# A change to a kernel

A Trainium2 kernel in raw Bass. Each change is traced through the code before it is run; then its result is given, and at the end why.

## The inputs

From the reference program:

~~~python
D_MODEL = 1024
BATCH = 1
SEQ = 512
DEPTH = 2
CHUNK = 64
RMS_EPS = 1e-6
DN_WIDTH = D_MODEL // 2
DN_DHEAD = 128
DN_HEADS = DN_WIDTH // DN_DHEAD
DN_CONV = 4
SA_WIDTH = D_MODEL // 4
SA_DHEAD = 64
SA_HEADS = SA_WIDTH // SA_DHEAD
SA_DKV = SA_DHEAD
IDX_HEADS = 4
IDX_DHEAD = 64
IDX_TOPK_MAX = 256
Q_BLOCK = 128
HG_WIDTH = D_MODEL // 4
HG_DHEAD = 64
HG_HEADS = HG_WIDTH // HG_DHEAD
D_MIX = DN_WIDTH + SA_WIDTH + HG_WIDTH
D_FF = 2816
FFN_CONV = 3
SPLIT_SIZES = (DN_WIDTH, DN_WIDTH, DN_WIDTH, DN_WIDTH, DN_HEADS, DN_HEADS,
               SA_WIDTH, SA_DKV, SA_DKV, IDX_HEADS * IDX_DHEAD, IDX_DHEAD, IDX_HEADS,
               HG_WIDTH, HG_WIDTH, HG_WIDTH, HG_WIDTH)
D_IN = sum(SPLIT_SIZES)
SPLIT_POINTS = tuple(int(p) for p in np.cumsum(SPLIT_SIZES)[:-1])
HEAD_DIM = 64
LRU_WIDTH = D_MODEL // 2
LRU_BLOCKS = LRU_WIDTH // HEAD_DIM
SB_HEADS = D_MODEL // 256
FOX_HEADS = D_MODEL // 256
SB_WIDTH = SB_HEADS * HEAD_DIM
CONV_WIDTH = 4
LRU_C = 8.0
def setup_inputs(seed=0):
    out = dict(first_inputs(seed))
    for name, value in second_inputs(seed + 1).items():
        if name != "x":
            out[name + "_2"] = value
    return out
def setup_inputs(seed=0):
    import zlib
    import numpy as np
    out = dict(_drawn_inputs(seed))
    spreads = {}
    factors = {'hg_lb': 7.337,
     'hg_norm': 2.996,
     'b_fgate_2': 34.216,
     'conv_b_2': 2.889,
     'b_rgate_2': 57.214,
     'b_igate_2': 32.888,
     'g_qk_2': 3.513}
    for name, (base, spread) in spreads.items():
        noise = np.random.default_rng([zlib.crc32(name.encode()), seed]).standard_normal(out[name].shape)
        drawn = base * np.exp(spread * noise) if base else spread * noise
        out[name] = __import__('jax').numpy.asarray(drawn.astype(out[name].dtype))
    for name, factor in factors.items():
        out[name] = (out[name] * factor).astype(out[name].dtype)
    return out
~~~

## The kernel

This version passes the check below. Parts that the changes do not touch are left out, as marked.

~~~python
from contextlib import ExitStack, contextmanager
import concourse.bass as bass
from concourse import mybir
F32 = mybir.dt.float32
F32R = mybir.dt.float32r
I32 = mybir.dt.int32
ALU = mybir.AluOpType
ACT = mybir.ActivationFunctionType
AX = mybir.AxisListType.X
P = 128
T = 512
NT = T // P
D = 1024
KD = D // P
# ... lines 15 to 42 left out
ADA = 9 * D
ADA_W = 384
NA = ADA // ADA_W // 2
AJ = ADA_W // P
# ... lines 47 to 74 left out
B_TAP, B_DNC, B_DNN, B_HGN, B_LB = 0, 2 * NF, 2 * NF + 48, 2 * NF + 49, 2 * NF + 50
A2_G, A2_ADA = 0, 24
B2_CW, B2_CB, B2_BR, B2_BI, B2_LAM, B2_GM, B2_QK, B2_C = 0, 16, 20, 24, 28, 32, 40, 42
class Event:
    def __init__(self, nc, ctx, name):
        self.sem = ctx.enter_context(nc.semaphore(name))
        self.name = name
        self.seen = {}
    def restart(self, key):
        self.seen[key] = [0, 0]
    def next(self, eng, n=1):
        at = self.seen.setdefault(id(eng), [0, 0])
        at[1] += n
        eng.wait_ge(self.sem, at[0] + at[1])
    def ring(self, eng, depth):
        at = self.seen.setdefault(id(eng), [0, 0])
# ... lines 91 to 101 left out
def loop(eng, times, per):
    base = {}
    for e in per:
        at = e.seen.setdefault(id(eng), [0, 0])
        base[e] = at[0] + at[1]
    with eng.Fori(0, times) as i:
        for e, n in per.items():
            e.seen[id(eng)] = [i * n + base[e], 0]
        yield i
        for e, n in per.items():
            assert e.seen[id(eng)][1] == n, (e.name, e.seen[id(eng)][1], n)
    for e, n in per.items():
        e.seen[id(eng)] = [base[e] + times * n, 0]
def program(nc, a, out):
    ctx = ExitStack()
    with ctx:
        def sb(name, *shape, dt=F32):
            return ctx.enter_context(nc.sbuf_tensor(name, list(shape), dt))
        def ev(name):
            return Event(nc, ctx, name)
        ps = ctx.enter_context(nc.psum_tensor("ps", [P, 8, 512], F32))
        xT = sb("xT", P, KD, T)
        at_h = (nc.sbuf_base + 31) // 32 * 32
        hT = sb("hT", P, KD, T)
# ... lines 126 to 136 stand in the diff
        negtri = sb("negtri", P, P)
        negones = sb("negones", P, P)
        strict = sb("strict", P, P)
        causaladd = sb("causaladd", P, T)
        chunkadd = sb("chunkadd", P, P)
        reset = sb("reset", P, T)
        hsel = sb("hsel", P, 4, P)
        epsc = sb("epsc", P, 1)
# ... lines 145 to 150 stand in the diff
        tiny = sb("tiny", 4, 2, 8)
        head = sb("head", 4, 8)
        lbs = sb("lbs", P, 2, 2)
        lb = sb("lb", P, 3, 2)
# ... lines 155 to 161 left out
        at_a = (nc.sbuf_base + 31) // 32 * 32
        arena = sb("arena", P, AN)
        def rounded(name, at_, *shape):
            return nc.alloc_sbuf_tensor_at(name, [P, *shape], F32R, offset=at_a + 4 * at_)
# ... lines 166 to 290 left out
        PAST = (5, 6)
# ... lines 292 to 301 left out
        s_raw = ev("s_raw")
        s_turn = ev("s_turn")
        h_sum = ev("h_sum")
        h_hi = ev("h_hi")
        small_hi = ev("small_hi")
# ... lines 307 to 312 stand in the diff
        const_ready = ev("const_ready")
        rows_clear = ev("rows_clear")
        xt_done = ev("xt_done")
        xt_copied = ev("xt_copied")
        pt_done = ev("pt_done")
# ... lines 318 to 324 left out
        dve_order = ev("dve_order")
        act_order = ev("act_order")
        pool_order = ev("pool_order")
# ... lines 328 to 333 left out
        sq_used = ev("sq_used")
        std_done = ev("std_done")
        rec_done = ev("rec_done")
# ... lines 337 to 464 left out
        def _(sp):
# ... lines 466 to 468 left out
            def slot(halves, i=None):
# ... lines 470 to 475 left out
                for dst, src in halves(p):
                    sp.dma_start(dst, src).then_inc(w_loaded[p].sem, 16)
# ... lines 478 to 483 left out
            def ffn(up, down):
                with sp.Fori(0, NF // 2) as i:
                    for j in range(2):
                        slot(lambda p: [(wring[:, p, h, :, :],
                                         up[:, :, bass.ds(i * (2 * P) + (j * P + h * F), P)])
# ... lines 489 to 501 left out
            def at_layer(src, l):
                return src[bass.ds(l, 1)].rearrange("l p k f -> (l p) k f")
# ... lines 504 to 508 left out
            def rows(dst, src, part):
                sp.dma_start(dst, src).then_inc(p_loaded[part].sem, 16)
            def rows_1a(l, part):
                A = prow[:, 0, l, 0, :]
                fc = a["ffn_conv"][l].rearrange("t (j p) -> (t j) p", p=P)
                rows(A[A_TAP:A_G, :], fc[0:4 * NF, :], part)
                for n, key in enumerate(("g_mix_pre", "g_mix_post", "g_ffn_pre", "g_ffn_post")):
                    rows(A[A_G + 8 * n:A_G + 8 * n + 8, :], a[key][l].rearrange("(k p) -> k p", p=P), part)
            def rows_1b(l, part):
                B = prow[:, 0, l, 1, :]
                fc = a["ffn_conv"][l].rearrange("t (j p) -> (t j) p", p=P)
                rows(B[B_TAP:B_DNC, :], fc[4 * NF:6 * NF, :], part)
                rows(B[B_DNC:B_DNN, :], a["dn_conv"][l].rearrange("t (j p) -> (t j) p", p=P), part)
                rows(B[B_DNN:B_DNN + 1, :], a["dn_norm"][l:l + 1, :], part)
                for h in range(2):
                    rows(B[B_HGN:B_HGN + 1, 64 * h:64 * h + 64], a["hg_norm"][l:l + 1, :], part)
                rows(B[B_LB:B_LB + 4, :], a["hg_lb"].rearrange("l (j p) -> (l j) p", p=P), part)
                rows(tiny[:, l, 0:1], a["dn_a_log"][l].rearrange("(h o) -> h o", o=1), part)
                rows(tiny[:, l, 1:2], a["dn_dt_bias"][l].rearrange("(h o) -> h o", o=1), part)
                rows(tiny[:, l, 2:3], a["b_fgate_2"][l].rearrange("(h o) -> h o", o=1), part)
            def rows_2(l, part):
                A, B = prow[:, 1, l, 0, :], prow[:, 1, l, 1, :]
                rows(A[A2_G:A2_G + 24, :], a["g_norm_2"][l].rearrange("j (k p) -> (j k) p", p=P), part)
                rows(A[A2_ADA:A2_ADA + 72, :], a["b_ada_2"][l].rearrange("(k p) -> k p", p=P), part)
                rows(B[B2_CW:B2_CW + 16, :], a["conv_w_2"][l].rearrange("t (j p) -> (t j) p", p=P), part)
                for at_, key in ((B2_CB, "conv_b_2"), (B2_BR, "b_rgate_2"), (B2_BI, "b_igate_2"),
                                 (B2_LAM, "lru_lambda_2"), (B2_GM, "g_mix_out_2")):
                    n = 8 if at_ == B2_GM else 4
                    rows(B[at_:at_ + n, :], a[key][l].rearrange("(k p) -> k p", p=P), part)
                for h in range(2):
                    rows(B[B2_QK:B2_QK + 2, 64 * h:64 * h + 64], a["g_qk_2"][l], part)
                rows(B[B2_C:B2_C + 8, :], a["c_2"].rearrange("b (k p) -> (b k) p", p=P), part)
            rows_1a(0, 0)
            for l in range(DEPTH):
# ... lines 543 to 563 left out
                ffn(at_layer(up1, l), dn1[bass.ds(l, 1)].rearrange("l f d -> (l f) d"))
            for l in range(DEPTH):
                begin(l * (SLOTS_2 // 2) + DEPTH * SLOTS_1 // 2)
                up = [up2[bass.ds(l, 1), j].rearrange("l p k f -> (l p) k f") for j in range(2)]
                dn = [dn2[bass.ds(l, 1), j].rearrange("l f d -> (l f) d") for j in range(2)]
# ... lines 569 to 584 left out
        def _(g):
            for ap, v in ((prow[:], 0.0), (ident[:], 0.0), (ones[:], 1.0), (bdones[:], 0.0), (level[:], 0.0),
                          (negtri[:], -1.0), (negones[:], -1.0), (strict[:], 1.0), (causaladd[:], 0.0),
                          (chunkadd[:], 0.0), (reset[:], 1.0), (hsel[:], 0.0), (epsc[:], EPS), (stair[:], 0.0), (rstd[:], 1.0)):
                g.memset(ap, v).then_inc(rows_clear.sem, 1)
            rows_clear.next(g, 15)
            def select(v, op, fill, base, ch, pat):
                g.affine_select(out=v, in_=v, compare_op=op, fill=fill, base=base,
                                pattern=pat, channel_multiplier=ch).then_inc(pool_order.sem, 1)
                pool_order.next(g)
            def put(ap, v):
                g.memset(ap, v).then_inc(pool_order.sem, 1)
                pool_order.next(g)
# ... lines 598 to 603 stand in the diff
            pool_order.next(g)
            select(chunkmin[:], ALU.is_ge, 0.0, 0, -1, [[1, P]])
            g.tensor_scalar(chunkmin[:], chunkmin[:], -1.0, -NEG, ALU.add, ALU.mult).then_inc(pool_order.sem, 1)
            pool_order.next(g)
            for i, L in enumerate(LEVELS):
# ... lines 609 to 627 left out
            def conditioning(src, col):
                for n in range(NA * KD):
                    i, m = n_ada[0], n % KD
                    n_ada[0] += 1
                    if i >= 2:
                        g.wait_ge(ada_step.sem, i - 1)
                    at_ = n // KD * ADA_W
                    g.dma_start(wada[:, i % 2, :], src[:, m, bass.ds(col + at_, ADA_W)])\
                        .then_inc(ada_loaded[i % 2].sem, 16)
            def low_parts(o, lo, ks):
                for n, k in enumerate(ks):
                    g.wait_ge(o_hi.sem, n + 1)
                    g.tensor_tensor(lo[:, k, :], o[:, k, :], hh[:, k, :].bitcast(F32), ALU.subtract)\
                        .then_inc(o_lo.sem, 1)
            for l in range(DEPTH):
                for n in range(POOL_SPLITS):
                    p, h = (11 + n // 2) % 2, n % 2
                    if n == POOL_SPLITS - 2:
# ... lines 646 to 650 left out
                        for m in range(BY_POOL, HG_ITEMS):
                            L = LEVELS[m // 2]
                            x = hb[m % 2].rearrange("p (n c) -> p n c", c=2 * L)
                            g.wait_ge(hg_qk.sem, 2 * (m - 1))
                            g.tensor_tensor(he[m % 2].rearrange("p (n c) -> p n c", c=2 * L), x,
                                            x[:, :, L - 1:L].broadcast_to([P, T // (2 * L), 2 * L]), ALU.subtract)\
                                .then_inc(hg_sub.sem, 1)
                    g.wait_ge(w_hi.sem, l * TILES_1 + 21 + n)
                    g.tensor_tensor(wl[:, h, :, :], wring[:, p, h, :, :], wh[:, h, :, :].bitcast(F32), ALU.subtract)\
# ... lines 660 to 665 left out
            for l in range(DEPTH):
                g.dma_start(wsm[:, :, :], w2[bass.ds(l, 1)].rearrange("l p k f -> (l p) k f")[:, :, FXF:FXF + 4])\
# ... lines 668 to 670 left out
                for n, key in enumerate(("w_rgate_2", "w_igate_2")):
                    for o in range(2):
                        g.wait_ge(h_ready.sem, DEPTH * 2 * KD + l * 3 * KD + 2 * KD)
                        src = a[key][bass.ds(l, 1)].rearrange("l (j e) i o -> e i (l j) o", e=2)[o]
# ... lines 675 to 692 left out
                for n in range(2):
                    g.wait_ge(w_hi.sem, DEPTH * TILES_1 + l * TILES_2 + 3 * NF + 21 + n)
                    g.tensor_tensor(wl[:, n, :, :], wring[:, 0, n, :, :], wh[:, n, :, :].bitcast(F32), ALU.subtract)\
# ... lines 696 to 702 left out
        def _(s):
            link = Order(s, act_order)
            n_sq = [0]
            n_norm = [0]
            place = [0, 0, 0]
            n_split = [0]
            mm_done.seen[id(s)] = [0, 1]
            def begin(turns):
                for x in in_mixers:
                    x.restart(id(s))
# ... lines 713 to 726 left out
            def raw(dst, b, tiles_behind):
                at_ = mm_done.seen[id(s)]
                s.wait_ge(mm_done.sem, at_[0] + at_[1] - tiles_behind)
                s.activation(dst, ps[:, b, :], ACT.Copy).then_inc(v_raw.sem, 1)
                s.drain().then_inc(mm_free.sem, 1)
            def parts(shift=None):
                for k in range(KD):
# ... lines 734 to 736 left out
                    else:
                        s.activation(hh[:, k, :], sq[:, k % 4, :], ACT.Identity, bias=shift(k))\
# ... lines 739 to 744 left out
                if layer:
                    s.wait_ge(mixers_clear.sem, layer)
            def square(src):
                if n_sq[0] >= 4:
# ... lines 749 to 766 stand in the diff
                if k >= 4:
                    s.wait_ge(sq_used.sem, n_sq[0] + k - 3)
                s.activation(sq[:, sum_slot(k), :], src, ACT.Square).then_inc(sq_ready.sem, 1)
                if k == KD - 1:
                    n_sq[0] += KD
            def wide_norm(srcs, before=None, summed=False):
                for k, src in enumerate(srcs):
                    if before:
                        before(k)
                    if summed:
                        sum_square(k, src)
                    else:
                        square(src)
                s.wait_ge(sq_used.sem, n_sq[0])
                s.activation(std[0:NT, 0:P], ps[0:NT, 7, 0:P], ACT.Sqrt, bias=epsc[0:NT, 0:1], scale=1.0 / D)\
                    .then_inc(nr_std.sem, 1)
            def row_root(b, N, cols, n):
                s.wait_ge(sq_used.sem, n_sq[0])
                link(s.activation(std[0:N, 0:cols], ps[0:N, b, 0:cols], ACT.Ln, bias=epsc[0:N, 0:1], scale=1.0 / n))
                s.activation(rstd[0:N, 0:cols], std[0:N, 0:cols], ACT.Exp, scale=-0.5).then_inc(nr_done.sem, 1)
            def softmax(lgb, prb, mxb, smb, pTb, beside=None):
                def exp(i):
# ... lines 789 to 792 left out
                    s.activation(prb[:, i % 4, 0:K], lgb[:, i % 4, 0:K], ACT.Exp, scale=-1.0,
                                 bias=mxb[:, i % 4:i % 4 + 1], accum_out=smb[:, i % 4, 0:1])\
# ... lines 795 to 809 left out
            def up_weight(i, j, h):
                at_ = P + B_TAP + h * NF + j
                return par[:, :, :].rearrange("p a b -> p (a b)")[:, bass.ds(i * 2 + at_, 1)]
            def ffn(func, conv_first, after=None):
                s.preload_act_table(func)
                def tap(i, j, h):
                    if conv_first:
                        act_ready.ring(s, 2) if h == 0 else None
                        s.activation(conv[:, h, j, :], ps[:, 2 * j + h, :], ACT.Copy, scale=up_weight(i, j, h))\
# ... lines 819 to 831 left out
                per = {mm_done: 4, act_ready: 2}
                if conv_first:
                    per[act_in] = 2
                pairs(0, None)
                with loop(s, NF // 2 - 2, per) as i:
# ... lines 837 to 845 left out
            def gates_softplus(dst, tmp, bias):
                link(s.activation(tmp[0:4, :], dst[0:4, :], ACT.Abs))
                link(s.activation(tmp[0:4, :], tmp[0:4, :], ACT.Exp, scale=-1.0))
            s.preload_act_table_set("sqrt_and_others")
            s.wait_ge(rows_clear.sem, 15)
            for n in range(NT):
                if n % 2 == 0:
                    s.wait_ge(x_loaded[n // 2].sem, 16)
                link(s.activation(hT[:, 2 * n:2 * n + 2, :].rearrange("p a b -> p (a b)"), xs[:, n, :], ACT.Square,
                                  accum_out=std[:, n:n + 1]))
            s.activation(std[:, NT:2 * NT], std[:, 0:NT], ACT.Sqrt, bias=epsc[:, 0:1], scale=1.0 / D)\
                .then_inc(nr_std.sem, 1)
            for l in range(DEPTH):
# ... lines 859 to 881 left out
                def tap(j):
                    if j >= 2:
                        s.wait_ge(silu_done.sem, j - 1)
                    s.activation(cbuf[:, j % 2, :], ps[:, j % 4, :], ACT.Copy,
                                 scale=par[:, 1, B_DNC + 36 + j:B_DNC + 37 + j]).then_inc(conv_tap.sem, 1)
# ... lines 887 to 917 left out
                s.wait_ge(sq_used.sem, n_sq[0])
                s.activation(std[0:32, 0:P], ps[0:32, 7, 0:P], ACT.Sqrt, bias=epsc[0:32, 0:1])\
                    .then_inc(std_done.sem, 1)
# ... lines 921 to 929 left out
                s.activation(gtmp[0:4, :], gtmp[0:4, :], ACT.Ln, bias=1.0).then_inc(g_soft.sem, 1)
# ... lines 931 to 937 left out
                for q in range(2):
                    s.activation(hk[q], hk_in[q], ACT.Copy, scale=lb[:, 1, q:q + 1]).then_inc(act_order.sem, 1)
# ... lines 940 to 942 left out
                def decay(m):
# ... lines 944 to 947 left out
                    s.activation(he[m % 2], he[m % 2], ACT.Exp, scale=-1.0).then_inc(hg_exp.sem, 1)
                def parted(m):
# ... lines 950 to 957 left out
                    dst = qm[m % 2].rearrange("p (n h c) -> p n h c", h=2, c=c)
                    for h in range(2):
                        s.activation(dst[:, :, h, :], src.rearrange("p (n c) -> p n c", c=c), ACT.Copy,
                                     scale=bdones[:, 64 * h:64 * h + 1]).then_inc(hg_ke.sem, 1)
# ... lines 962 to 970 left out
                def uw(h, *keys):
                    for key in keys:
                        s.wait_ge(dn_p.sem, dn_count(*key))
                        src = ps[:, dn_bank(*key), :]
                        if key[0] == "U":
                            dst = dnT[:, 8 + key[1], :]
                        else:
                            dst = dnT[:, 4 + 2 * key[1]:6 + 2 * key[1], :]\
                                .rearrange("p h (n e c) -> p h n e c", n=NT, e=2)[:, :, :, key[2], :]
                            src = src.rearrange("p (h n c) -> p h n c", h=2, n=NT)
                        s.activation(dst, src, ACT.Copy).then_inc(dn_a.sem, 1)
# ... lines 982 to 1014 left out
                def deviation(N, cols, n):
                    s.wait_ge(sq_used.sem, n_sq[0])
                    s.wait_ge(rec_done.sem, n_norm[0])
                    n_norm[0] += 1
                    s.activation(std[0:N, 0:cols], ps[0:N, 7, 0:cols], ACT.Sqrt, bias=epsc[0:N, 0:1], scale=1.0 / n)\
                        .then_inc(std_done.sem, 1)
# ... lines 1021 to 1053 left out
            for l in range(DEPTH):
# ... lines 1055 to 1064 left out
                def down_square(d):
                    if d == 1:
                        link(s.activation(hgw[:, 0:4], par[:, 1, B2_LAM:B2_LAM + 4], ACT.Abs))
                        s.activation(hgw[:, 4:8], hgw[:, 0:4], ACT.Exp, scale=-1.0).then_inc(g_abs.sem, 1)
# ... lines 1069 to 1079 left out
                def gate(j):
# ... lines 1081 to 1087 left out
                    s.activation(lr_t[j], lr_t[j], ACT.Tanh, scale=hgw[:, 12 + j:13 + j]).then_inc(lr_tanh.sem, 1)
                for n in range(3, 21):
# ... lines 1090 to 1092 left out
                    if n == 4:
# ... lines 1094 to 1096 left out
                        s.activation(ftmp[0:4, :], ftmp[0:4, :], ACT.Ln, bias=1.0).then_inc(ff_ln.sem, 1)
# ... lines 1098 to 1104 left out
                    if n == 17:
                        for j in range(4):
                            lr_rec.next(s)
                            s.activation(lr_t[j], lr_t[j], ACT.Sqrt).then_inc(lr_root.sem, 1)
# ... lines 1109 to 1184 left out
        def _(pe):
# ... lines 1186 to 1188 left out
            n_sq = [0]
            n_norm = [0]
# ... lines 1191 to 1265 left out
            def norm_part(k, n, lhsT=None):
                sq_ready.next(pe)
                if k == 0 and n_norm[0]:
                    pe.wait_ge(std_done.sem, n_norm[0])
                pe.matmul(ps[:, 7, :], ones[:, 0:P] if lhsT is None else lhsT, sq[:, n_sq[0] % 4, :],
                          start=k == 0, stop=k == n - 1).then_inc(sq_used.sem, 1)
                n_sq[0] += 1
                if k == n - 1:
                    n_norm[0] += 1
            def norm(n, lhsT=None):
                for k in range(n):
                    norm_part(k, n, lhsT)
            def row_norms(n):
                for m in range(n):
                    stair_part(m, n)
                n_norm[0] += 1
            def stair_part(m, n):
                R = NT * n
                sq_ready.next(pe)
                if m == 0 and n_norm[0]:
                    pe.wait_ge(std_done.sem, n_norm[0])
                for t in range(NT):
                    j = NT * m + t
                    i = pe.matmul(ps[0:R, 7, 0:P], stair[:, 31 - j:31 - j + R],
                                  sq[:, n_sq[0] % 4, t * P:(t + 1) * P], start=j == 0, stop=j == R - 1)
                i.then_inc(sq_used.sem, 1)
                n_sq[0] += 1
            def row_casts(first, last):
                pe.wait_ge(rec_done.sem, n_norm[0])
                for m in range(first, last):
                    bc_used.ring(pe, 3)
                    for t in range(NT):
                        j = NT * m + t
                        i = pe.matmul(ps[:, 1 + m % 3, t * P:(t + 1) * P], ident[:, j:j + 1].broadcast_to([P, P]),
                                      rstd[:, 0:P], start=True, stop=True)
# ... lines 1301 to 1337 left out
            def row_part(b, k, n):
                sq_ready.next(pe)
                if k == 0 and n_norm[0]:
                    pe.wait_ge(std_done.sem, n_norm[0])
                for t in range(NT):
                    m = pe.matmul(ps[0:NT, b, 0:P], stair[:, 31 - t:31 - t + NT],
                                  sq[:, n_sq[0] % 4, t * P:(t + 1) * P],
                                  start=k == 0 and t == 0, stop=k == n - 1 and t == NT - 1)
                m.then_inc(sq_used.sem, 1)
                n_sq[0] += 1
            def total_parts(b):
                pe.wait_ge(sq_used.sem, n_sq[0] + KD - 2)
                if n_norm[0]:
                    pe.wait_ge(std_done.sem, n_norm[0])
                for j, slot in enumerate((0, sum_slot(KD - 1))):
# ... lines 1353 to 1357 left out
                    m.then_inc(sq_used.sem, 1)
                n_sq[0] += KD
# ... lines 1360 to 1367 left out
                row_cast(6)
            def row_cast(b):
                nr_done.next(pe)
                for t in range(NT):
                    m = pe.matmul(ps[:, b, t * P:(t + 1) * P], ident[:, t:t + 1].broadcast_to([P, P]),
# ... lines 1373 to 1382 stand in the diff
                    for k in ks:
                        m = pe.transpose(ps[:, 4 + n, k % 4 * P:(k % 4 + 1) * P], xT[:, k, n * P:(n + 1) * P], ident[:])
                    if ks[-1] % 4 == 3:
                        m.then_inc(out_tr.sem, 1)
            def ffn(ada=False, squares=True, last=False):
                first_tiles()
                for j in range(2):
# ... lines 1390 to 1396 stand in the diff
                        if ada and j == 1:
                            conditioned(i)
                place[1] += NF
                for n in range(NF):
                    w = parts_ready()
# ... lines 1402 to 1422 left out
                    if ada and n == 1:
                        conditioned(NA - 2)
                    if ada and n == 12:
                        conditioned(NA - 1)
# ... lines 1427 to 1447 left out
            for n in range(NT):
                m = pe.matmul(ps[:, 6, n * P:(n + 1) * P], rstd[:, n:n + 1].broadcast_to([P, P]), ident[:],
# ... lines 1450 to 1453 left out
            for l in range(DEPTH):
# ... lines 1455 to 1499 left out
                n_norm[0] += 1
# ... lines 1501 to 1504 left out
                pe.wait_ge(mm_free.sem, mm_free.seen[id(pe)][0] + mm_free.seen[id(pe)][1] + 2)
                def beside(i):
                    m = i // 2
                    if i % 2 and m < 8:
                        if m == 0:
                            pe.wait_ge(v_copied.sem, 1)
                            pe.wait_ge(rec_done.sem, n_norm[0])
# ... lines 1512 to 1712 left out
                pe.wait_ge(rec_done.sem, n_norm[0])
# ... lines 1714 to 1719 left out
                def sums(q):
# ... lines 1721 to 1725 left out
                    i.then_inc(sq_used.sem, 1)
# ... lines 1727 to 1744 left out
                pe.wait_ge(rec_done.sem, n_norm[0])
# ... lines 1746 to 1755 left out
            for l in range(DEPTH):
# ... lines 1757 to 1762 left out
                def column_sums(m):
                    sq_ready.next(pe)
                    if m == 0:
                        pe.wait_ge(std_done.sem, n_norm[0])
# ... lines 1767 to 1770 left out
                    i.then_inc(sq_used.sem, 1)
# ... lines 1772 to 1817 left out
                def scores(h):
                    q = h // 2
                    if h == 0:
                        at = mm_free.seen[id(pe)]
# ... lines 1822 to 1825 left out
                    for b in range(NT):
                        N = T - b * P
                        pe.matmul(ps[:, b, 0:N], sbk[:, h, b * P:(b + 1) * P], sbq[:, q, b * P:T],
                                  start=True, stop=True).then_inc(sb_z.sem, 1)
                def past(m):
                    h, b = m // NT, m % NT
                    N, q, at = T - b * P, h // 2, PAST[m % 2]
# ... lines 1833 to 1838 left out
                    pe.matmul(ps[:, at, 0:N], sbk[:, h, b * P:(b + 1) * P], sbq[:, q, b * P:T], start=True, stop=False)
                    for j in range(b, NT):
                        i = pe.matmul(ps[:, at, (j - b) * P:N], negtri[:] if j == b else negones[:],
                                      Ls[h % 2][:, j, 0:T - j * P], start=False, stop=j == NT - 1)
                    i.then_inc(sb_p.sem, 1)
                def breaks(m):
                    h, b = m // NT, m % NT
                    N, r = T - b * P, 64 * (h % 2)
# ... lines 1847 to 1851 left out
                    pe.matmul(ps[r:r + 64, 7, b * P:T], vtok[:, b, h * 64:h * 64 + 64], wsb[:, b, 0:N],
# ... lines 1853 to 1895 left out
        def _(v):
            link = Order(v, dve_order)
            mm_done.seen[id(v)] = [0, 1]
            def begin(first_bank):
                for x in in_mixers:
                    x.restart(id(v))
# ... lines 1902 to 1910 left out
            n_sq = [0]
            half = [0, 0]
            def split(whole=False):
# ... lines 1914 to 1917 left out
                v.tensor_tensor(wl[:, w, :, :], wring[:, p, h, :, :], wh[:, w, :, :].bitcast(F32), ALU.subtract)\
# ... lines 1919 to 1921 left out
                    half[:] = [1 - p, 0]
                else:
                    half[1] = 1
            def filled(n=1):
# ... lines 1926 to 1936 stand in the diff
                rec_done.next(v)
            def factors(m):
                bc_done.next(v)
                return ps[:, 1 + m % 3, :]
            def sum_add(k):
                v.wait_ge(sq_ready.sem, n_sq[0] + k + 1)
                if k > 1:
                    v.wait_ge(sq_used.sem, n_sq[0] + k - 1)
                v.tensor_tensor(sq[:, 0, :], sq[:, 0, :], sq[:, sum_slot(k), :], ALU.add).then_inc(sq_used.sem, 1)
                if k == KD - 2:
                    n_sq[0] += KD
            def wide_root(splits=0, columns=False):
                v.drain()
                nr_std.next(v)
                if columns:
                    v.reciprocal(rstd[:, 0:NT], std[:, NT:2 * NT]).then_inc(nr_done.sem, 1)
                else:
                    v.reciprocal(rstd[0:NT, 0:P], std[0:NT, 0:P]).then_inc(nr_done.sem, 1)
# ... lines 1955 to 1957 left out
            def pre_norm(g, shift=None, splits=0, columns=False):
                wide_root(splits, columns)
                def low(k):
                    h_hi.next(v)
                    if shift is None:
                        i = v.tensor_tensor(hl[:, k, :], sq[:, k % 4, :], hh[:, k, :].bitcast(F32), ALU.subtract)
                    else:
                        i = v.scalar_tensor_tensor(hl[:, k, :], sq[:, k % 4, :], shift(k), hh[:, k, :].bitcast(F32),
                                                   ALU.add, ALU.subtract)
# ... lines 1967 to 1974 left out
            def post_norm(y, g, splits=0):
                wide_root(splits)
                for k in range(KD + 1):
                    if k < KD:
                        v.scalar_tensor_tensor(y[:, k, :], y[:, k, :], g(k), ps[:, 6, :], ALU.mult, ALU.mult)\
                            .then_inc(dve_order.sem, 1)
                    if k:
                        dve_order.next(v)
# ... lines 1983 to 1985 left out
            def last_low_parts(o, lo):
                for k in (6, 7):
                    v.wait_ge(o_hi.sem, k + 1)
                    v.tensor_tensor(lo[:, k, :], o[:, k, :], hh[:, k, :].bitcast(F32), ALU.subtract)
                v.drain().then_inc(mix_ready.sem, 1)
            def taps(dst, b, w, n, bias=None):
                if bias is None:
                    link(v.tensor_scalar(dst, ps[:, b, :], w(n - 1), None, ALU.mult))
                else:
                    link(v.tensor_scalar(dst, ps[:, b, :], w(n - 1), bias, ALU.mult, ALU.add))
                for s_ in range(1, n):
                    i = v.scalar_tensor_tensor(dst[:, s_:T], ps[:, b, 0:T - s_], w(n - 1 - s_), dst[:, s_:T],
# ... lines 1998 to 2003 left out
            def softmax(lgb, prb, mxb, smb, mask, dst, beside=None):
# ... lines 2005 to 2012 left out
                def scale(i):
                    K = (i // 4 + 1) * P
                    at_exp.next(v)
                    link(v.reciprocal(smb[:, i % 4, 1:2], smb[:, i % 4, 0:1]))
                    v.tensor_scalar(prb[:, i % 4, 0:K], prb[:, i % 4, 0:K], smb[:, i % 4, 1:2], None, ALU.mult)\
                        .then_inc(at_norm.sem, 1)
                def take_out(i):
# ... lines 2020 to 2022 left out
                    v.tensor_copy(dst[r:r + 64, h // 2, t * P:(t + 1) * P], ps[r:r + 64, b, 0:P])\
                        .then_inc(at_out.sem, 1)
                for i in range(20):
                    if i < 16:
                        top(i)
                    if 1 <= i < 17:
                        scale(i - 1)
# ... lines 2030 to 2033 left out
            def conditioning():
# ... lines 2035 to 2038 left out
                ada_step.ring(v, 1)
                if k == 0:
                    i = v.tensor_scalar(ada_sum[:, :], wada[:, 0, :], cact[:, 0:1], None, ALU.mult)
                else:
                    if k == KD - 1:
                        ada_used.ring(v, 1)
# ... lines 2045 to 2050 stand in the diff
                    o = A_TAP + 2 * NF * s_ + h * NF + j
                    return par[:, :, :].rearrange("p a b -> p (a b)")[:, bass.ds(i * 2 + o, 1)]
                def later(i, j, h):
                    act_tap.next(v)
                    b, dst = filled(), conv[:, h, j, :]
                    link(v.scalar_tensor_tensor(dst[:, 1:T], ps[:, b, 0:T - 1], w(i, j, h, 1), dst[:, 1:T],
                                                ALU.mult, ALU.add))
                    v.scalar_tensor_tensor(dst[:, 2:T], ps[:, b, 0:T - 2], w(i, j, h, 0), dst[:, 2:T],
                                           ALU.mult, ALU.add)
                    free()
                def parted(i, j):
                    k = bass.ds(i * (2 * T) + j * T, T)
                    link(v.tensor_copy(ah[:, k], conv[:, 0, j, :]))
                    v.tensor_tensor(al[:, k], conv[:, 0, j, :], ah[:, k].bitcast(F32), ALU.subtract)\
# ... lines 2065 to 2069 left out
                def pairs(i, before=None, last=False):
                    for j in range(2):
                        if conv_first:
# ... lines 2073 to 2077 left out
                            if j or before is not None:
                                product(i if j else before, 1 - j)
# ... lines 2080 to 2091 left out
                            split(whole=last and j == 1)
                            beside()
                            parted(i, j)
                            beside()
                per = {mm_done: 4, w_hi: 4, dve_order: 4, act_gelu: 2}
# ... lines 2097 to 2102 stand in the diff
                    pairs(i + 1, i)
                if ada:
                    n_ada[0] += KD * (NF // 2 - 3)
                pairs(NF // 2 - 1, NF // 2 - 2, True)
                if conv_first:
                    product(NF // 2 - 1, 1)
                v.drain()
                for n in range(NF):
# ... lines 2111 to 2119 left out
                                v.wait_ge(out_tr.sem, m + 1)
                                v.tensor_copy(result[:, m, 0:HALF], ps[:, 4 + m, :]).then_inc(out_cp.sem, 1)
                    if n + 2 < NF:
                        split(whole=True)
                    if 2 <= n < 2 + KD:
# ... lines 2125 to 2131 stand in the diff
            v.tensor_copy(par[:, 0, :], pall[:, 0, 0, 0, :]).then_inc(pt_copied.sem, 1)
            for i in range(2 * NT):
                n, o = i // 2, i % 2
                v.wait_ge(xt_done.sem, i + 1)
                v.tensor_copy(xT[:, 4 * o:4 * o + 4, n * P:(n + 1) * P],
# ... lines 2137 to 2143 left out
            def rest_of_rows():
# ... lines 2145 to 2153 left out
                for o in range(2):
                    v.tensor_tensor(hgw[:, 4 + 2 * o:6 + 2 * o], hgw[:, 2 * o:2 * o + 2], hgw[:, 12:14], ALU.subtract)
                v.drain().then_inc(pt_copied.sem, 1)
            def bounds():
                v.wait_ge(c_act.sem, 2)
                link(v.tensor_tensor(hgw[:, 12:14], hgw[:, 8:10], hgw[:, 10:12], ALU.add))
                link(v.reciprocal(hgw[:, 12:14], hgw[:, 12:14]))
# ... lines 2161 to 2164 left out
                v.tensor_tensor(lbs[:, 0, :], hgw[:, 4:6], hgw[:, 4:6], ALU.subtract)
                v.tensor_tensor(lbs[:, 1, :], hgw[:, 14:16], hgw[:, 4:6], ALU.subtract)
                v.drain()
                lower_bounds(0)
            for l in range(DEPTH):
# ... lines 2170 to 2240 left out
                for j in range(12):
                    conv_tap.next(v)
                    b, dst = filled(), cbuf[:, j % 2, :]
# ... lines 2244 to 2263 left out
                def turned(b, dst):
                    v_turn.next(v)
                    v.tensor_copy(dst, ps[:, b, :].rearrange("p (n c) -> p n c", n=NT)).then_inc(v_copied.sem, 1)
# ... lines 2267 to 2300 left out
                def exponent(m):
                    if m >= BY_POOL:
                        return
                    L = LEVELS[m // 2]
# ... lines 2305 to 2318 left out
                def selected(m):
# ... lines 2320 to 2322 left out
                    if m < HG_ITEMS:
                        i, q = m // 2, m % 2
                        L, src = LEVELS[i], ps[:, GRAM[q], :]
                        dst = Ah[q].rearrange("p n (h b o c) -> p (n h) b o c", h=2, o=2, c=L)
# ... lines 2327 to 2392 left out
                for i in range(1, 6):
# ... lines 2394 to 2398 left out
                    for p in range(2):
# ... lines 2400 to 2402 left out
                        v.tensor_tensor(pair(Rm, p), pair(Rm, p), src, ALU.subtract).then_inc(dn_v.sem, 1)
# ... lines 2404 to 2432 left out
                for c in range(NC):
                    r, n, par_ = C * (c % 2), c // 2, c % 2
                    for g_ in range(2):
                        rc_ws.next(v)
                        v.tensor_tensor(u[r:r + C, par_, 2 * g_:2 * g_ + 2, :],
                                        dnT[r:r + C, 8 + 2 * g_:10 + 2 * g_, n * P:(n + 1) * P],
                                        ps[r:r + C, 1 + g_, 0:2 * P].rearrange("p (h c) -> p h c", h=2),
                                        ALU.subtract).then_inc(rc_u.sem, 1)
# ... lines 2441 to 2498 left out
                v.reciprocal(rstd[:, 0:16], std[:, 0:16]).then_inc(rec_done.sem, 1)
# ... lines 2500 to 2526 left out
            for l in range(DEPTH):
# ... lines 2528 to 2582 left out
                def recurrence():
                    for j in range(4):
# ... lines 2585 to 2587 left out
                        v.reciprocal(lr_a[j], lr_a[j]).then_inc(lr_rec.sem, 1)
                        yield
                        lr_sig.next(v)
                        v.tensor_tensor(lr_i[j], lr_i[j], uT[:, j, :], ALU.mult).then_inc(dve_order.sem, 1)
                        yield
                        dve_order.next(v)
                    for j in range(4):
# ... lines 2595 to 2598 left out
                        v.tensor_tensor(lr_t[j], lr_t[j], lr_i[j], ALU.mult).then_inc(dve_order.sem, 1)
# ... lines 2600 to 2613 left out
                def fx_norm(m):
                    dst, src = fxq if m < 2 else fxk, fxraw[:, m, :]
# ... lines 2616 to 2671 left out
                def raw(h, b):
                    N = T - b * P
                    sb_sp.next(v)
                    v.scalar_tensor_tensor(Ls[h % 2][:, b, 0:N], ps[:, b, 0:N], 0.0, sbt[:, b, 0:N], ALU.max, ALU.add)                        .then_inc(sb_used.sem, 1)
# ... lines 2676 to 2678 left out
                def least(m):
                    N = T - m % NT * P
# ... lines 2681 to 2683 left out
                    v.tensor_scalar(wsb[:, m % NT, 0:N], ps[:, PAST[m % 2], 0:N], 0.0, None, ALU.min)                        .then_inc(sb_min.sem, 1)
# ... lines 2685 to 2790 left out
~~~

## The check

Each version is built for the chip and then run in the instruction-level simulator with its race detector on. The run must end, and the outputs must be finite and agree with the reference within bounds. A version can fail by a data race, a semaphore race, a deadlock, NaN or inf, wrong values, a read of memory that it has not written, or a refusal by the build. The simulator fills memory that was never written with NaN and refuses most reads of bytes that still belong to an earlier tile. The race detector takes semaphore waits and drains, with what follows from them, as order. Queue order serves between TensorE's matmuls and transposes, except in the row-tile case below; on another engine it does not order a compute instruction's write after an earlier compute instruction's read, whatever the distance. It also counts as data races, when nothing orders them, two engines on one PSUM bank and 32-partition quadrant, reads included; two matmuls from different row tiles of one tiling mode into one bank and quadrant; and two Pool instructions in which different Q7 cores both read or both write the same 16 partitions, the cores being counted from each operand's start partition. A wait on an engine's compute instruction covers its earlier compute instructions. Most reads of SBUF or PSUM bytes last written under another tensor's name are refused, padding included.

## Change 1, to the kernel above

~~~diff
--- before.py
+++ after.py
@@ -126,11 +126,12 @@
         hh = nc.alloc_sbuf_tensor_at("hh", [P, KD, T], F32R, offset=at_h)
         wring = sb("wring", P, 2, 2, 8, P)
         sq = sb("sq", P, 4, T)
-        std = sb("std", P, T)
-        rstd = sb("rstd", P, T)
+        std = sb("std", P, P)
+        rstd = sb("rstd", P, P)
         ident = sb("ident", P, P)
         stair = sb("stair", P, 63)
         ones = sb("ones", P, 512)
+        ones_r = sb("ones_r", P, 2, dt=F32R)
         bdones = sb("bdones", P, P)
         chunkmin = sb("chunkmin", P, P)
         level = sb("level", P, 6, P)
@@ -145,6 +146,8 @@
         wada = sb("wada", P, 2, ADA_W)
         ada_sum = sb("ada_sum", P, ADA_W)
         ada_out = sb("ada_out", P, ADA_W)
+        ada_hi = sb("ada_hi", P, ADA_W, dt=F32R)
+        ada_lo = sb("ada_lo", P, ADA_W, dt=F32R)
         mods = sb("mods", P, 2, ADA // P)
         pall = sb("pall", P, 2, 2, 2, P)
         par = sb("par", P, 2, P)
@@ -307,6 +310,7 @@
         ada_loaded = [ev("ada_loaded0"), ev("ada_loaded1")]
         ada_step = ev("ada_step")
         ada_used = ev("ada_used")
+        ada_parts = ev("ada_parts")
         small_lo = ev("small_lo")
         x_loaded = [ev("x_loaded0"), ev("x_loaded1")]
         p_loaded = [ev("p_first"), ev("p_second"), ev("p_rest")]
@@ -598,6 +602,8 @@
             select(ident[:], ALU.not_equal, 1.0, 0, 1, [[-1, P]])
             g.sem_inc(const_ready.sem, 1)
             put(stair[:, 31:32], 1.0)
+            g.tensor_copy(ones_r[:, :], ones[:, 0:2]).then_inc(pool_order.sem, 1)
+            pool_order.next(g)
             for h in range(2):
                 put(bdones[64 * h:64 * h + 64, 64 * h:64 * h + 64], 1.0)
             g.tensor_copy(chunkmin[:], bdones[:]).then_inc(pool_order.sem, 1)
@@ -749,18 +755,6 @@
                     s.wait_ge(sq_used.sem, n_sq[0] - 3)
                 s.activation(sq[:, n_sq[0] % 4, :], src, ACT.Square).then_inc(sq_ready.sem, 1)
                 n_sq[0] += 1
-            def norm(srcs, n, before=None, rows=False):
-                for k, src in enumerate(srcs):
-                    if before:
-                        before(k)
-                    square(src)
-                s.wait_ge(sq_used.sem, n_sq[0])
-                if n_norm[0]:
-                    s.wait_ge(rec_done.sem, n_norm[0])
-                n_norm[0] += 1
-                R, N = (NT * len(srcs), P) if rows else (P, T)
-                s.activation(std[0:R, 0:N], ps[0:R, 7, 0:N], ACT.Sqrt, bias=epsc[0:R, 0:1], scale=1.0 / n)\
-                    .then_inc(std_done.sem, 1)
             def sum_square(k, src):
                 if k == 0:
                     s.wait_ge(sq_used.sem, n_sq[0])
@@ -1373,10 +1367,11 @@
                                   rstd[:, 0:P], start=True, stop=True)
                 m.then_inc(nr_cast.sem, 1)
             def conditioned(n):
-                ada_step.next(pe, KD)
+                ada_parts.next(pe)
                 for j in range(AJ):
-                    m = pe.matmul(ps[:, 5, bass.ds(n * AJ + j, 1)], ada_out[:, j * P:(j + 1) * P], ones[:, 0:1],
-                                  start=True, stop=True)
+                    col = ps[:, 5, bass.ds(n * (2 * AJ) + 2 * j, 2)]
+                    pe.matmul(col, ada_hi[:, j * P:(j + 1) * P], ones_r[:, 0:2], start=True, stop=False)
+                    m = pe.matmul(col, ada_lo[:, j * P:(j + 1) * P], ones_r[:, 0:2], start=False, stop=True)
                 m.then_inc(ada_used.sem, 1)
             def out_part(ks):
                 for n in range(NT):
@@ -1390,7 +1385,7 @@
                     tile()
                 per = {mm_free: 4, w_lo: 4}
                 if ada:
-                    per[ada_step] = KD
+                    per[ada_parts] = 1
                 with loop(pe, NF // 2 - 1, per) as i:
                     for j in range(4):
                         tile()
@@ -1926,11 +1921,6 @@
                 mm_done.next(v, n)
                 n_mm[0] += n
                 return (n_mm[0] - 1) % 4
-            def root():
-                v.drain()
-                std_done.next(v)
-                v.reciprocal(rstd[:, :], std[:, :]).then_inc(rec_done.sem, 1)
-                rec_done.next(v)
             def row_roots(n):
                 std_done.next(v)
                 v.reciprocal(rstd[0:NT * n, 0:P], std[0:NT * n, 0:P]).then_inc(rec_done.sem, 1)
@@ -2045,6 +2035,12 @@
                     i = v.scalar_tensor_tensor((ada_out if k == KD - 1 else ada_sum)[:, :], wada[:, k % 2, :],
                                                cact[:, k:k + 1], ada_sum[:, :], ALU.mult, ALU.add)
                 i.then_inc(ada_step.sem, 1)
+                if k == KD - 1:
+                    done = ada_step.seen[id(v)]
+                    v.wait_ge(ada_step.sem, done[0] + done[1])
+                    link(v.tensor_copy(ada_hi[:, :], ada_out[:, :]))
+                    v.tensor_tensor(ada_lo[:, :], ada_out[:, :], ada_hi[:, :].bitcast(F32), ALU.subtract)\
+                        .then_inc(ada_parts.sem, 1)
             def ffn(dst, evicted, conv_first=False, ada=False, squares=True, last=False):
                 beside = conditioning if ada else lambda: None
                 def w(i, j, h, s_):
@@ -2097,6 +2093,7 @@
                 if conv_first:
                     per[act_tap], per[dve_order] = 4, 8
                 if ada:
+                    per[dve_order] += 1
                     per.update({ada_loaded[0]: 4 * 16, ada_loaded[1]: 4 * 16, ada_step: KD, ada_used: 1})
                 pairs(0)
                 with loop(v, NF // 2 - 2, per) as i:
@@ -2125,7 +2122,7 @@
                         beside()
                     if ada and n == 18:
                         v.wait_ge(ada_used.sem, n_ada[0] // KD)
-                        v.tensor_copy(dst, ps[:, 5, 0:AJ * NA])
+                        v.tensor_copy(dst, ps[:, 5, 0:2 * AJ * NA:2])
                 mm_done.seen[id(v)][1] += NF
             v.wait_ge(pt_done.sem, 1)
             link(v.tensor_copy(pall[:, 0, 0, 0, :], ps[:, 4, 0:P]))
~~~

### Trace

1. Inventory.
- SBUF: `std` and `rstd` go from [128,512] to [128,128] F32. New are `ones_r` [128,2] F32R and `ada_hi`, `ada_lo` [128,384] F32R.
- Semaphores: new `ada_parts`.
- Pool: one `tensor_copy` from `ones` to `ones_r`, counted on `pool_order`.
- ACT: `norm` removed. DVE: `root` removed.
- PE: `conditioned` waits `ada_parts` instead of eight `ada_step`, and issues two matmuls per j into two columns of bank 5. Its loop table changes from `ada_step: KD` to `ada_parts: 1`.
- DVE: `conditioning` gains a self wait, a linked copy and a subtract. The loop table gains one `dve_order`. The readout of bank 5 becomes `0:2 * AJ * NA:2`.

2. Space. `std` and `rstd` give back 2 × 384 × 4 = 3072 bytes per partition. `ada_hi` and `ada_lo` take 2 × 384 × 4 = 3072. `ones_r` adds 8 bytes, perhaps padded to 32. The growth is at most tens of bytes, and the total cannot be formed because `AN` and other tensors are left out. The arena's start is recomputed from `nc.sbuf_base` rounded to 32, so `rounded` offsets follow it.

3. Does any use of `std` or `rstd` reach past column 127? Printed uses include `std[0:NT, 0:P]`, `std[0:32, 0:P]`, `std[:, NT:2 * NT]`, `rstd[:, 0:16]`, `rstd[:, 0:P]`, `rstd[:, n:n + 1]` and `rstd[0:NT * n, 0:P]`, all within 128. `row_root` and `deviation` take `cols`, whose callers are left out. The only printed uses at width 512, the memset of `rstd` aside, were in `norm` with N = T and in `root`, both removed. The memset `(rstd[:], 1.0)` covers the smaller tensor whole.

4. Which waits went with the removed blocks? `norm` held `s.wait_ge(rec_done.sem, n_norm[0])` and the increment of `std_done`; `root` held `std_done.next(v)` and the increment of `rec_done`. No printed line calls ACT's `norm` or DVE's `root`; the PE's own `norm` is a different closure. A call in an unprinted line would be a name error, and none is shown. The counters `n_sq` and `n_norm` remain defined and are used by `square` and `deviation`.

5. `ones_r`: who orders its write before the PE reads it? `const_ready` is incremented before the copy, so that increment does not cover it. The copy is followed by `pool_order.next(g)`, so Pool cannot go on until it completes. Only later does Pool reach `conditioning(src, col)`, whose `g.dma_start(wada...)` increments `ada_loaded`. DVE multiplies `wada` after that load, then increments `ada_parts`, and `ada_parts.next(pe)` precedes the matmul. The chain is copy, Pool wait, DMA, DVE, PE, and it orders the write. The source `ones` is covered by `rows_clear.next(g, 15)`: the list of memsets has fifteen entries. The new increment and its `next` are paired, so later `pool_order` targets shift together.

6. DVE chain at k = 7. `ada_step.ring(v, 1)` is called once per k, and `ada_step: KD` in the loop table says it advances the count by one each time. After it the count names the instruction about to be issued: for the first group, k = 7 is number 8. The new `v.wait_ge(ada_step.sem, done[0] + done[1])` comes after `i.then_inc(ada_step.sem, 1)`, so it waits for 8, which that very instruction supplies. No cycle is possible, and `ada_out` has landed before the copy. The body of `ring` is partly left out, but the loop's assertion fixes its advance. In a loop trip the base is `i * 8 + base`, an expression of the kind `next` also waits on.

7. `link(v.tensor_copy(ada_hi, ada_out))` orders `ada_hi` before the subtract that reads it through `bitcast(F32)`. The Trainium skill warns, on its VectorE page, that the DRAIN after every DVE op does not make a same-engine read-after-write safe; the two semaphore waits answer that. Both inputs of the subtract start at partition 0, so their quadrants agree. The outputs are F32R from F32, the form already used for `wl`.

8. Write-after-read on the three buffers. For group n ≥ 1, `ada_used.ring(v, 1)` at k = 7 waits for the PE's n earlier `ada_used` increments, before `ada_out` is rewritten. Group n−1's `ada_used` follows its matmuls, which waited on `ada_parts`, carried by the subtract. So the subtract's reads of `ada_out` and `ada_hi`, and the PE's reads of `ada_hi` and `ada_lo`, all finish first. `ada_sum` and `wada` keep `ada_step` as before.

9. Loop counts. NF = 2816/128 = 22 and NA = 9216/384/2 = 12. PE loop: NF//2 − 1 = 10 trips with `conditioned(i)` for n = 0..9, then 10 and 11, so 12 waits on `ada_parts`. DVE: eight `ada_step` per trip means one k = 7 per trip, hence one more link, and `per[dve_order] += 1` gives 5, or 9 with `conv_first`, since the increment stands after that assignment. The assertion balances if `link` advances once, as its use elsewhere indicates.
   Could a pending `dve_order` increment be open when `beside()` runs, so that the link waits one short? The printed neighbours `later` and `parted` link at once; lines 2080 to 2091 are left out.

10. Could PE and DVE block each other? PE needs `ada_parts` n+1; DVE needs `ada_used` n for that group. Previously the PE waited for the k = 7 increment, which came two instructions earlier on the same queue. Nothing between them waits on the PE, so no new cycle arises.

11. PSUM bank 5. Column index is 6n + 2j: first 0, 2, 4; n = 5 gives 30, 32, 34; last n = 11, j = 2 gives 70 and 71. That is 72 fp32 columns, 288 bytes, inside 2 KiB. For each pair of columns, `start=True` writes, then `start=False` adds. The PSUM page says a first matmul clears bits over the whole bank and quadrants but not data; the add follows directly on the same queue with its columns' bits set, and earlier columns are already complete. The moving operand is two equal ones, so both columns hold the same sum.

12. Readout: `0:72:2` yields 36 elements at 6n + 2j, in the order 3n + j, matching the former `0:36` and `dst`. It waits for `ada_used` equal to `n_ada[0] // KD`, so all matmuls are done. The next ffn's first `conditioned` follows an `ada_parts` issued after this copy on DVE, which covers the copy. A strided fp32 read of PSUM is legal for VectorE.

13. Values: high plus low restores the fp32 sum up to a small residue, and ones are exact. The matmul operands are both F32R, K = 128, M = 128, N = 2.

14. Weighing: no printed fault was found. Remaining risks are hidden callers with `cols` above 128, a hidden caller of a removed helper, and the few bytes of space. The riskiest new access is the PE read of `ada_hi`/`ada_lo`, closed by `.then_inc(ada_parts.sem, 1)` with `ada_parts.next(pe)` and, backwards, by `ada_used.ring(v, 1)`. The forecast is that the version will pass.

Verdict before the run: it passes the check (chance of passing: 84 in 100).

### Result

The version passed the check. It also gave the right result on a Trainium2 chip.

## Why change 1 passed

A near version read memory that it had not written, or went out of bounds:

~~~text
RuntimeError: Attempt to read data for sbuf tensor ones_r_50 (id: 16) accessed memory that's potentially conflicting with
  - ones (line 119, 
~~~

From that version to this one:

~~~diff
--- before.py
+++ after.py
@@ -131,7 +131,6 @@
         ident = sb("ident", P, P)
         stair = sb("stair", P, 63)
-        at_o = (nc.sbuf_base + 31) // 32 * 32
         ones = sb("ones", P, 512)
-        ones_r = nc.alloc_sbuf_tensor_at("ones_r", [P, 512], F32R, offset=at_o)
+        ones_r = sb("ones_r", P, 2, dt=F32R)
         bdones = sb("bdones", P, P)
         chunkmin = sb("chunkmin", P, P)
@@ -604,4 +603,6 @@
             g.sem_inc(const_ready.sem, 1)
             put(stair[:, 31:32], 1.0)
+            g.tensor_copy(ones_r[:, :], ones[:, 0:2]).then_inc(pool_order.sem, 1)
+            pool_order.next(g)
             for h in range(2):
                 put(bdones[64 * h:64 * h + 64, 64 * h:64 * h + 64], 1.0)
~~~

The fragile point is the PE's new moving operand `ones_r[:, 0:2]`. It needs F32R ones that were written under its own name before the first read.

The rule comes from the check: most reads of bytes last written under another tensor's name are refused. In the near version `ones_r` was placed at `at_o`, taken just before `ones = sb("ones", P, 512)`, so it was a second name for those bytes. Only the memset of `ones` filled them. The message reports that a read of `ones_r_50` is "potentially conflicting with" `ones`. It does not name the reading instruction; the matmuls in `conditioned` are the likely one.

Here `ones_r = sb("ones_r", P, 2, dt=F32R)` has its own bytes, and `g.tensor_copy(ones_r[:, :], ones[:, 0:2])` writes both columns that are read. `pool_order.next(g)` holds Pool until the copy lands. The `wada` DMA, the DVE product and `ada_parts.next(pe)` then carry that order to the PE, although Pool's call of `conditioning` and DVE's load wait are not printed. The first increment of `const_ready` cannot serve, because it comes before the copy.

The trace in hindsight. The forecast was right. Step 5 decided it: it gives `ones_r` a writer and a chain to the PE, though it does not state the name rule that the near run shows. Recounted: fifteen memsets, NA 12, PE trips 10, last columns 70 and 71, 36 elements read out. Steps 3, 4, 5, 6 and 9 leaned on left-out lines: the callers' `cols`, calls of removed helpers, the load wait, the body of `ring`, and lines inside `pairs`. The pass settles the doubts about the removed helpers, the space and the loop counts for this check. The chip run gave the right result as well.

To carry over. When a change adds a retyped constant operand, check which instruction writes those bytes under that very name, and what orders that write before the first read, since most reads of bytes last written under another name are refused by this checker.
